# A change to a kernel

A Trainium2 kernel in Tile. Each change is traced through the code before it is run; then its result is given, and at the end why.

## The inputs

From the reference program:

~~~python
D_MODEL = 2048
BATCH = 1
SEQ = 512
DEPTH = 2
DEC_BATCH = 8
DEC_SEQ = 8
PAST_LEN = 4096
PAGE_SIZE = 128
D_MIX = D_MODEL
POOL_WIDTH = D_MIX // 2
POOL_WINDOWS = (2, 4, 8, 16)
POOL_GROUPS = len(POOL_WINDOWS)
POOL_GROUP_DIM = POOL_WIDTH // POOL_GROUPS
POOL_BUF = max(POOL_WINDOWS) - 1
RET_WIDTH = D_MIX - POOL_WIDTH
RET_HEADS = 4
RET_DK = RET_WIDTH // RET_HEADS
RET_DV = RET_WIDTH // RET_HEADS
RET_CHUNK = 128
ROPE_BASE = 10000.0
PLE_DIM = 256
EPS = 1e-6
SPLITS = (POOL_WIDTH, 2 * POOL_WIDTH, 2 * POOL_WIDTH + RET_HEADS * RET_DK,
          2 * POOL_WIDTH + 2 * RET_HEADS * RET_DK, 2 * POOL_WIDTH + 2 * RET_HEADS * RET_DK + RET_WIDTH)
IN_COLS = 2 * POOL_WIDTH + 2 * RET_HEADS * RET_DK + 2 * RET_WIDTH
kernel_name = "hybrid_pool_retention_decoder_step"
_drawn_inputs = setup_inputs
def setup_inputs(seed: int = 0) -> dict:
    key = jax.random.key(seed)
    ks = jax.random.split(key, 20)
    f32 = jnp.float32
    nrm = lambda k, shape, s: jax.random.normal(k, shape, f32) * s
    return {
        "x_prompt": nrm(ks[0], (BATCH, SEQ, D_MODEL), 1.0),
        "x_sample": nrm(ks[1], (DEC_BATCH, DEC_SEQ, D_MODEL), 1.0),
        "state_ret": nrm(ks[2], (DEPTH, DEC_BATCH, RET_HEADS, RET_DK, RET_DV), 0.5),
        "state_pool": nrm(ks[3], (DEPTH, DEC_BATCH, POOL_BUF, POOL_WIDTH), 1.0),
        "p_prompt": nrm(ks[4], (DEPTH, BATCH, SEQ, PLE_DIM), 1.0),
        "p_sample": nrm(ks[5], (DEPTH, DEC_BATCH, DEC_SEQ, PLE_DIM), 1.0),
        "w_in": nrm(ks[6], (DEPTH, D_MODEL, IN_COLS), D_MODEL ** -0.5),
        "w_pool": nrm(ks[7], (DEPTH, POOL_GROUPS, POOL_GROUP_DIM, POOL_GROUP_DIM), POOL_GROUP_DIM ** -0.5),
        "pool_scale": 1.0 + nrm(ks[8], (DEPTH, POOL_WIDTH), 0.02),
        "w_out": nrm(ks[9], (DEPTH, D_MIX, D_MODEL), D_MIX ** -0.5),
        "pre_g": 1.0 + nrm(ks[10], (DEPTH, D_MODEL), 0.02),
        "post_g": 1.0 + nrm(ks[11], (DEPTH, D_MODEL), 0.02),
        "w_ple": nrm(ks[12], (DEPTH, PLE_DIM, D_MODEL), PLE_DIM ** -0.5),
        "ple_g": 1.0 + nrm(ks[13], (DEPTH, D_MODEL), 0.02),
        "w_ple_gate": nrm(ks[14], (DEPTH, D_MODEL, D_MODEL), D_MODEL ** -0.5),
        "b_ple_gate": nrm(ks[15], (DEPTH, D_MODEL), 0.02),
    }
def setup_inputs(seed=0):
    import zlib
    import numpy as np
    out = dict(_drawn_inputs(seed))
    spreads = {}
    factors = {'pool_scale': 12.669, 'post_g': 7.836, 'ple_g': 15.225, 'b_ple_gate': 8.0}
    for name, (base, spread) in spreads.items():
        noise = np.random.default_rng([zlib.crc32(name.encode()), seed]).standard_normal(out[name].shape)
        drawn = base * np.exp(spread * noise) if base else spread * noise
        out[name] = __import__('jax').numpy.asarray(drawn.astype(out[name].dtype))
    for name, factor in factors.items():
        out[name] = (out[name] * factor).astype(out[name].dtype)
    return out
~~~

## The kernel

This version passes the check below. Parts that the changes do not touch are left out, as marked.

~~~python
from contextlib import ExitStack
import concourse.bass as bass
import concourse.tile as tile
from concourse import mybir
from concourse._compat import with_exitstack
F32 = mybir.dt.float32
F32R = mybir.dt.float32r
I32 = mybir.dt.int32
AF = mybir.ActivationFunctionType
ALU = mybir.AluOpType
PSUM = bass.MemoryType.PSUM
P = 128
L = 2
KT = 16
NP = 512
NB = 8
NS = 8
NT = NP + NB * NS
HN = NT // 2
NH = 4
DK = 256
WINDOWS = (2, 4, 8, 16)
BUF = 15
SEG = BUF + NS
EW = BUF + NP + NB * SEG
EPS = 1e-6
HB = 32
def halves(ap):
    return ap.rearrange("p (a b) -> p a b", a=2)
@with_exitstack
def decoder_kernel(ctx: ExitStack, tc: tile.TileContext, a, decay8):
# ... lines 32 to 38 stand in the diff
        return sb.tile(list(shape), dt, tag=f"m{i}", name=f"m{i}", bufs=1)
    class Ring:
        def __init__(self, first, n):
            self.first, self.n, self.i = first, n, 0
        def tile(self, shape=(P, NT), dt=F32):
            t = slot(self.first + self.i, shape, dt)
            self.i = (self.i + 1) % self.n
            return t
    def tmp():
        return buf("tmp")
    def load_const(name, shape):
        t = sb.tile(shape, F32, name="c_" + name)
        nc.sync.dma_start(out=t, in_=a[name])
        return t
    ones = sb.tile([P, P], F32, name="ones")
    nc.vector.memset(ones, 1.0)
    def dram(name, n=KT):
        return [tc.dram_tile([P, NT], F32, name=f"{name}{i}") for i in range(n)]
    x_dram, m_dram = dram("x"), [dram(f"m{l}") for l in range(L)]
    ple_dram = [dram(f"ple{l}") for l in range(L)]
    gate_dram = [dram(f"gate{l}") for l in range(L)]
    proj_dram = [dram(f"proj{l}", 48) for l in range(L)]
    def split(hi, lo, src, scale=None):
        if scale is None:
            nc.scalar.copy(hi, src)
            nc.vector.tensor_tensor(out=lo, in0=src, in1=hi.bitcast(F32), op=ALU.subtract)
        else:
            nc.scalar.activation(hi, src, AF.Copy, scale=scale)
            nc.vector.scalar_tensor_tensor(
                out=lo, in0=src, scalar=scale, in1=hi.bitcast(F32), op0=ALU.mult, op1=ALU.subtract
            )
    def load_weights(src):
        raw = buf("raw", (P, 16, P))
        nc.sync.dma_start(out=raw, in_=src)
        return raw
    def split_part(src):
        hi = buf("wh", (P, 4, P), F32R)
        lo = buf("wl", (P, 4, P), F32R)
        split(hi, lo, src)
        return hi, lo
    def split_weights(raw, first, n):
        parts = [split_part(raw[:, c:c + 4]) for c in range(first, first + n, 4)]
        return [(parts[k // 4][0][:, k % 4], parts[k // 4][1][:, k % 4]) for k in range(n)]
    def mm3(out, wh, wl, xh, xl, start, stop, **kw):
        nc.tensor.matmul(out, wh, xh, start=start, stop=False, **kw)
# ... lines 84 to 94 stand in the diff
                for h in range(2):
                    nc.tensor.matmul(
                        acc[:, h, :HN], u, v[:, h * HN:(h + 1) * HN],
                        start=(i == 0 and passno == 0), stop=(i == n - 1 and passno == 2),
                    )
        return acc[:, :, :HN]
    def operands(xs):
        ops = {n: [] for n in ("b11", "t1", "t2", "t3", "t4", "b21", "b22")}
        for j in range(4):
            x1, x2 = xs(2 * j), xs(2 * j + 1)
            b11, b12 = x1[:, :HN], x1[:, HN:]
            b21, b22 = x2[:, :HN], x2[:, HN:]
            o = slot(j, (P, 2, HN), F32R)
            split(o[:, 0], o[:, 1], b11)
            ops["b11"].append((o[:, 0], o[:, 1]))
            t12 = tmp()
            nc.vector.tensor_tensor(out=t12[:, :HN], in0=b12, in1=b11, op=ALU.subtract)
            nc.vector.tensor_tensor(out=t12[:, HN:], in0=b22, in1=t12[:, :HN], op=ALU.subtract)
            t34 = tmp()
            nc.vector.tensor_tensor(out=t34[:, :HN], in0=b22, in1=b12, op=ALU.subtract)
            nc.vector.tensor_tensor(out=t34[:, HN:], in0=b21, in1=t12[:, HN:], op=ALU.subtract)
            for base, src, n1, n2 in ((4, t12, "t1", "t2"), (12, t34, "t3", "t4"), (20, x2, "b21", "b22")):
                hi, lo = slot(base + 2 * j, (P, NT), F32R), slot(base + 2 * j + 1, (P, NT), F32R)
                split(hi, lo, src)
                ops[n1].append((hi[:, :HN], lo[:, :HN]))
                ops[n2].append((hi[:, HN:], lo[:, HN:]))
        return ops
    def unit(raw, ops, d0, d1, first):
        a11, a12, a21, a22 = (raw[:, 4 * i:4 * i + 4] for i in range(4))
        def combine(x, y, op, eng):
            s = buf("S", (P, 4, P))
            eng.tensor_tensor(out=s, in0=x, in1=y, op=op)
            return s
        def product(out, w, xs, start):
            wh, wl = split_part(w)
            for j, (xh, xl) in enumerate(xs):
                mm3(out, wh[:, j], wl[:, j], xh, xl, start and j == 0, j == 3, skip_group_check=True)
        def put(dst, src):
            if first:
                nc.scalar.copy(dst, src)
            else:
                nc.vector.tensor_tensor(out=dst, in0=dst, in1=src, op=ALU.add)
        def add(dst, src):
            nc.vector.tensor_tensor(out=dst, in0=dst, in1=src, op=ALU.add)
        acc = acc_tile()
        p, q = acc[:, 0, :HN], acc[:, 1, :HN]
        c11, c12, c21, c22 = d0[:, :HN], d0[:, HN:], d1[:, :HN], d1[:, HN:]
# ... lines 142 to 165 stand in the diff
    def rsqrt(out, sums, n):
        v, t = tmp(), tmp()
        nc.vector.tensor_scalar(halves(v), sums, 1.0 / n, EPS, op0=ALU.mult, op1=ALU.add)
        nc.vector.tensor_scalar(out.bitcast(I32), v.bitcast(I32), 1, None, op0=ALU.logical_shift_right)
        nc.vector.tensor_scalar(out.bitcast(I32), out.bitcast(I32), -1.0, float(0x5F3759DF), op0=ALU.mult, op1=ALU.add)
        for _ in range(3):
            nc.vector.scalar_tensor_tensor(out=t, in0=out, scalar=-0.5, in1=out, op0=ALU.mult, op1=ALU.mult)
            nc.vector.tensor_tensor(out=t, in0=t, in1=v, op=ALU.mult)
            nc.vector.scalar_tensor_tensor(out=out, in0=t, scalar=1.5, in1=out, op0=ALU.add, op1=ALU.mult)
    def square_into(acc, src, first):
        if first:
            nc.scalar.activation(acc, src, AF.Square)
        else:
            sq = tmp()
            nc.scalar.activation(sq if src.shape == sq.shape else halves(sq), src, AF.Square)
            nc.gpsimd.tensor_tensor(out=acc, in0=acc, in1=sq, op=ALU.add)
    vec = {n: load_const(n, [P, L, KT]) for n in ("pre_g", "post_g", "ple_g", "b_gate")}
    vec["pool_scale"] = load_const("pool_scale", [P, L, 8])
    consts = {}
# ... lines 185 to 192 stand in the diff
        for b in range(NB):
            bg, r = divmod(b, 4)
            rows = slice(32 * r, 32 * r + 32)
            s0 = s0_ring.tile((P, 2, DK))
            nc.sync.dma_start(out=s0, in_=a["state_ret"][l, b, h].rearrange("(t p) e -> p t e", p=P))
            for dt in range(2):
                nc.tensor.matmul(po_s[rows, bg], qrep[:, dt, b * 32:b * 32 + 32], s0[:, dt], start=(dt == 0), stop=(dt == 1))
            sp = bank((P, 2, DK))
            for dt in range(2):
                nc.tensor.matmul(sp[:, dt], kst[rows, bg, dt * P:(dt + 1) * P], vst[rows, bg], start=True, stop=True)
            nc.vector.scalar_tensor_tensor(out=s0, in0=s0, scalar=decay8[h], in1=sp, op0=ALU.mult, op1=ALU.add)
            nc.sync.dma_start(out=a["new_ret_s"][l, b, h].rearrange("(t p) e -> p t e", p=P), in_=s0)
    pairs = []
    for h in range(NH):
        pairs += [8 + h, 12 + h, 16 + h, 20 + h]
    groups = (3, 2, 1, 0)
    for g in groups:
        pairs += [g, 4 + g]
# ... lines 211 to 217 stand in the diff
            nc.scalar.activation(t, t, AF.Copy, scale=vec["pre_g"][:, l, k:k + 1])
            return t
# ... lines 220 to 226 stand in the diff
                i = 28 + 2 * (k - 8)
                hi, lo = slot(i, (P, NT), F32R), slot(i + 1, (P, NT), F32R)
                split(hi, lo, t, scale=vec["pre_g"][:, l, k:k + 1])
                r2.append((hi, lo))
            rB = buf("long")
            rsqrt(rB, bcast_sum(ss), KT * P)
            cos, sin = buf("long"), buf("long")
            nc.sync.dma_start(out=cos, in_=a["cos"])
            nc.sync.dma_start(out=sin, in_=a["sin"])
            nc.vector.tensor_tensor(out=cos, in0=cos, in1=rB, op=ALU.mult)
# ... lines 237 to 279 stand in the diff
            nc.gpsimd.tensor_tensor(out=x[0], in0=x[0], in1=u[1], op=ALU.subtract)
            nc.gpsimd.tensor_tensor(out=x[1], in0=x[1], in1=u[0], op=ALU.add)
# ... lines 282 to 288 stand in the diff
                yield g
        def split_prompt(x):
            out = []
            for t in x:
                hi, lo = b_ring.tile((P, NP), F32R), b_ring.tile((P, NP), F32R)
                split(hi, lo, t[:, :NP])
                out.append((hi, lo))
            return out
        def by_batch(t):
            return t.rearrange("p d (b t) -> p (d b) t", t=NS)
# ... lines 299 to 305 stand in the diff
            st = buf("u", (P, 2, 256))
            rep = st.rearrange("p d (b r t) -> p (d b) r t", r=4, t=NS)
            top, low = (slice(0, 2), slice(2, 4)) if hi_at == (0, 1) else (slice(0, 4, 2), slice(1, 4, 2))
            both = [P, 16, 2, NS]
            nc.scalar.copy(hi, t)
            hb = by_batch(hi.bitcast(F32)).unsqueeze(2).broadcast_to(both)
            nc.scalar.copy(rep[:, :, top], hb)
            nc.vector.tensor_tensor(out=rep[:, :, low], in0=by_batch(t).unsqueeze(2).broadcast_to(both), in1=hb, op=ALU.subtract)
            tp = bank((P, 2, DK))
            for bg in range(2):
                for dt in range(2):
                    nc.tensor.transpose(tp[:, bg, dt * P:(dt + 1) * P], st[:, dt, bg * P:(bg + 1) * P], consts["ident"])
            out = buf("u", (P, 2, DK), F32R)
            nc.scalar.copy(out, tp)
            return out
        def token_major(x, scale=None):
            out = []
            for j2 in range(2):
                tp = bank((P, 2, DK))
                for j in range(2):
                    for dt in range(2):
                        c = (2 * j2 + j) * P
                        nc.tensor.transpose(tp[:, j, dt * P:(dt + 1) * P], x[dt][:, c:c + P], consts["ident"])
# ... lines 329 to 337 left out
        def head(h):
            ident = consts["ident"]
            mask = buf("mask", (P, 640))
            nc.sync.dma_start(out=mask, in_=a["mask_p"][:, h])
            q = rotary(8 + h)
            qs = split_prompt(q)
            qd = sample_part(q, "qdec_s", h)
            qrep = buf("u", (P, 2, 256))
            nc.scalar.copy(
                qrep.rearrange("p d (b r t) -> p (d b) r t", r=4, t=NS),
                by_batch(qd).unsqueeze(2).broadcast_to([P, 16, 4, NS]),
            )
            k = rotary(12 + h)
            ks = split_prompt(k)
            kst = sample_rows(sample_part(k, "kdec_s", h), (0, 2))
            v = [rot_ring.tile() for _ in range(2)]
            for i, t in enumerate(columns(16 + h)):
                nc.vector.tensor_tensor(out=v[i], in0=t, in1=rB, op=ALU.mult)
            vt = token_major(v)
            vc = buf("smp", (P, 2, 64))
            for e in range(2):
                nc.scalar.copy(vc[:, e], v[e][:, NP:])
            vst = sample_rows(vc, (0, 1))
            tp = bank((P, 512))
            for dt in range(2):
# ... lines 363 to 369 stand in the diff
                sp = bank((P, 512))
                for dt in range(2):
                    mm3(sp[:, :n], ks[dt][0][:, j * P:(j + 1) * P], ks[dt][1][:, j * P:(j + 1) * P],
                        qs[dt][0][:, c0:], qs[dt][1][:, c0:], dt == 0, dt == 1)
                m0 = c0 - j * P + P
                sm = tmp()
                nc.vector.tensor_tensor(out=sm[:, :n], in0=sp[:, :n], in1=mask[:, m0:m0 + n], op=ALU.mult)
                sth, stl = st_ring.tile((P, NP), F32R), st_ring.tile((P, NP), F32R)
                split(sth[:, :n], stl[:, :n], sm[:, :n])
                for e in range(2):
                    mm3(po[:, e, c0:], vt[j][0][:, e * P:(e + 1) * P], vt[j][1][:, e * P:(e + 1) * P],
                        sth[:, :n], stl[:, :n], j == 0, j == 3)
            o = [rot_ring.tile() for _ in range(2)]
            for e in range(2):
                nc.scalar.copy(o[e][:, :NP], po[:, e])
            pss = bank((P, 512))
            for dt in range(2):
                nc.tensor.matmul(pss[:64, :64], k[dt][:, NP:], q[dt][:, NP:], start=(dt == 0), stop=(dt == 1))
            sts = buf("sts", (64, 64))
            nc.vector.tensor_tensor(out=sts, in0=pss[:64, :64], in1=consts["mask_s"][:, h], op=ALU.mult)
            pot = bank((P, 2, 64))
            for e in range(2):
# ... lines 392 to 398 stand in the diff
            pot = bank((P, 2, 2, P))
            for e in range(2):
                for bg in range(2):
                    nc.tensor.transpose(pot[:, e, bg], osb[:, bg, e * P:(e + 1) * P], ident)
            for e in range(2):
                os = o[e][:, NP:].rearrange("p (b t) -> p b t", t=NS)
                new = pot[:, e].rearrange("p g (b r t) -> p (g b) r t", r=4, t=NS)[:, :, 0]
                nc.vector.tensor_tensor(out=os, in0=os, in1=new, op=ALU.add)
            sq, sq2 = tmp(), tmp()
            nc.scalar.activation(sq, o[0], AF.Square)
            nc.scalar.activation(sq2, o[1], AF.Square)
            nc.gpsimd.tensor_tensor(out=sq, in0=sq, in1=sq2, op=ALU.add)
            ro = tmp()
            rsqrt(ro, bcast_sum(sq), DK)
            for e in range(2):
                nc.vector.tensor_tensor(out=o[e], in0=o[e], in1=ro, op=ALU.mult)
            kt = token_major(k, scale=consts["kdec"][:, h])
            sf = bank((P, 2, DK))
            for dt in range(2):
                for j in range(4):
                    mm3(sf[:, dt], kt[j][0][:, dt * P:(dt + 1) * P], kt[j][1][:, dt * P:(dt + 1) * P],
# ... lines 420 to 423 left out
            for i, g in enumerate(silu_gates(20 + h)):
                nc.vector.tensor_tensor(out=o[i], in0=o[i], in1=g, op=ALU.mult)
                nc.sync.dma_start(out=m_dram[l][8 + 2 * h + i], in_=o[i])
        def pool_group(g):
# ... lines 428 to 431 left out
            es = buf("u", (P, 2, NB, SEG))
            nc.sync.dma_start(out=es, in_=a["state_pool"][l, :, 2 * g:2 * g + 2])
            xs = []
            for i, t in enumerate(columns(g)):
                e = buf("d", (P, BUF + NP))
                nc.vector.memset(e[:, :BUF], 0.0)
                nc.vector.tensor_tensor(out=e[:, BUF:], in0=t[:, :NP], in1=rB[:, :NP], op=ALU.mult)
                nc.vector.tensor_tensor(
                    out=es[:, i, :, BUF:], in0=t[:, NP:].rearrange("p (b s) -> p b s", s=NS),
                    in1=rB[:, NP:].rearrange("p (b s) -> p b s", s=NS), op=ALU.mult,
                )
                nc.scalar.copy(npool[:, i, 0], e[:, NP:NP + BUF])
                nc.scalar.copy(npool[:, i, 1:], es[:, i, :, NS:])
                s, ss, sh = e, es[:, i], 1
                while sh < w:
                    n = tmp()[:, :BUF + NP]
                    m = buf("es", (P, NB, SEG))
                    lo = 2 * sh - 1
                    nc.gpsimd.tensor_tensor(out=n[:, lo:], in0=s[:, lo:], in1=s[:, sh - 1:BUF + NP - sh], op=ALU.add)
                    nc.gpsimd.tensor_tensor(out=m[:, :, lo:], in0=ss[:, :, lo:], in1=ss[:, :, sh - 1:SEG - sh], op=ALU.add)
                    s, ss, sh = n, m, 2 * sh
                p = tmp()
                nc.vector.tensor_tensor(out=p[:, :16], in0=s[:, BUF:BUF + 16], in1=consts["invcnt"][:, g], op=ALU.mult)
                nc.vector.tensor_tensor(out=p[:, :16], in0=p[:, :16], in1=e[:, BUF:BUF + 16], op=ALU.subtract)
                nc.vector.scalar_tensor_tensor(
                    out=p[:, 16:NP], in0=s[:, BUF + 16:], scalar=1.0 / w, in1=e[:, BUF + 16:], op0=ALU.mult, op1=ALU.subtract
                )
                nc.vector.scalar_tensor_tensor(
                    out=p[:, NP:].rearrange("p (b s) -> p b s", s=NS), in0=ss[:, :, BUF:], scalar=1.0 / w,
                    in1=es[:, i, :, BUF:], op0=ALU.mult, op1=ALU.subtract,
                )
                hi, lo = buf("u", (P, NT), F32R), buf("u", (P, NT), F32R)
                split(hi, lo, p)
                xs.append((hi, lo))
            nc.sync.dma_start(out=a["new_pool"][l, :, 2 * g:2 * g + 2], in_=npool)
# ... lines 467 to 473 stand in the diff
                    out=halves(y), in0=acc, scalar=vec["pool_scale"][:, l, kt:kt + 1], in1=halves(gate),
                    op0=ALU.mult, op1=ALU.mult,
                )
                nc.sync.dma_start(out=m_dram[l][kt], in_=y)
        for h in range(NH):
            head(h)
        out_ops = operands(mix_loader(l, 8))
        for g in groups:
            pool_group(g)
# ... lines 483 to 516 stand in the diff
            pp.append((hi, lo))
        ssp = buf("long")
        for c8 in range(2):
            raw = load_weights(a["w_ple"][l, :, c8 * 8:(c8 + 1) * 8].rearrange("p c k n -> p (c k) n"))
            w = split_weights(raw, 0, 16)
            for c in range(8):
                ct = c8 * 8 + c
                acc = gemm(w[2 * c:2 * c + 2], pp)
                t = tmp()
                nc.scalar.activation(halves(t), acc, AF.Copy, scale=vec["ple_g"][:, l, ct:ct + 1])
                if ct == 0:
                    nc.scalar.activation(halves(ssp), acc, AF.Square)
                else:
                    square_into(ssp, acc, False)
                nc.sync.dma_start(out=ple_dram[l][ct], in_=t)
        def residual(first):
# ... lines 533 to 539 stand in the diff
                )
                nc.gpsimd.tensor_tensor(out=m, in0=m, in1=xr, op=ALU.add)
                return m
            return xs
# ... lines 544 to 583 stand in the diff
        state = in_first(l, raws)
        ops = in_phase(l, raws, *state)
        out_phase(l, raws, ops)
def _tables(np):
    f = np.float32
    half = DK // 2
    inv = (10000.0 ** (-(np.arange(half, dtype=f) / f(half))).astype(np.float64)).astype(f)
    pos = np.concatenate([np.arange(NP), 4096 + np.tile(np.arange(NS), NB)]).astype(f)
    ang = (inv[:, None] * pos[None, :]).astype(np.float64)
    lg = np.log(f(1.0) - f(2.0) ** (f(-5.0) - np.arange(NH, dtype=f))).astype(np.float64)
    sc = DK ** -0.5
    p = np.arange(P)
    d = (np.arange(640) - P)[None, :] - p[:, None]
    mask = np.where(d[:, None] >= 0, np.exp(np.maximum(d, 0)[:, None] * lg[None, :, None]) * sc, 0.0)
    tok = np.arange(64)
    t, b = tok % NS, tok // NS
    ds = t[None, :] - t[:, None]
    ok = (b[None, :] == b[:, None]) & (ds >= 0)
# ... lines 602 to 609 stand in the diff
        "cos": np.cos(ang), "sin": np.sin(ang), "ident": np.eye(P),
        "kdec": kdec, "qdec_s": qdec_s, "kdec_s": kdec_s,
        "mask_s": mask_s, "mask_p": mask, "invcnt": invcnt,
    }
    return {k: np.ascontiguousarray(v.astype(f)) for k, v in tables.items()}, [float(np.exp(NS * g)) for g in lg]
def kernel(x_prompt, x_sample, state_ret, state_pool, p_prompt, p_sample, w_in, w_pool, pool_scale, w_out,
           pre_g, post_g, w_ple, ple_g, w_ple_gate, b_ple_gate):
    import numpy as np
    import concourse.bacc as bacc
    from concourse.bass_utils import run_bass_kernel_spmd
    def cols(w):
        l, k, c = w.shape
        return np.asarray(w).reshape(l, k // P, P, c // P, P).transpose(0, 3, 2, 1, 4)
    def strassen(w):
        l, k, c = w.shape
        w = np.asarray(w).reshape(l, k // (8 * P), 4, 2, P, c // (2 * P), 2, P)
        return w.transpose(0, 1, 5, 4, 6, 3, 2, 7).reshape(l, k // (8 * P), c // (2 * P), P, 16, P)
    def per_channel(v):
        return np.asarray(v).reshape(L, -1, P).transpose(2, 0, 1)
    arrays, decay8 = _tables(np)
    x = np.concatenate([np.asarray(x_prompt).reshape(NP, -1), np.asarray(x_sample).reshape(NB * NS, -1)])
    p = np.concatenate([np.asarray(p_prompt).reshape(L, NP, -1), np.asarray(p_sample).reshape(L, NB * NS, -1)], axis=1)
    sp = np.asarray(state_pool).reshape(L, NB, BUF, 8, P).transpose(0, 4, 3, 1, 2)
    sp = np.concatenate([sp, np.zeros(sp.shape[:-1] + (NS,), sp.dtype)], axis=-1)
    arrays.update(
        x=x.T.reshape(KT, P, NT).transpose(1, 0, 2),
        p=p.transpose(0, 2, 1).reshape(L, 2, P, NT).transpose(0, 2, 1, 3),
        state_ret=np.asarray(state_ret),
        state_pool=sp.reshape(L, P, 8, NB * SEG),
        w_in1=strassen(w_in)[:, 0],
        w_in2=np.asarray(w_in).reshape(L, 2, 8, P, 24, 2, P)[:, 1].transpose(0, 3, 2, 4, 1, 5).reshape(L, 24, P, 16, P),
        w_out=strassen(w_out)[:, ::-1], w_gate=strassen(w_ple_gate),
        w_ple=cols(w_ple).transpose(0, 2, 1, 3, 4),
        w_pool=np.asarray(w_pool).reshape(L, 4, 2, P, DK).transpose(0, 1, 3, 2, 4),
        pre_g=per_channel(pre_g), post_g=per_channel(post_g), ple_g=per_channel(ple_g),
        b_gate=per_channel(b_ple_gate), pool_scale=per_channel(pool_scale),
    )
    arrays = {k: np.ascontiguousarray(v) for k, v in arrays.items()}
    outs = {
        "y": (P, KT, NT), "new_ret_p": (L, NH, DK, DK), "new_ret_s": (L, NB, NH, DK, DK), "new_pool": (L, P, 8, 9, BUF),
    }
    nc = bacc.Bacc("TRN2", target_bir_lowering=False, num_devices=1, dynamic_dma_scratch_size=1024)
    aps = {k: nc.dram_tensor("in_" + k, v.shape, mybir.dt.from_np(v.dtype), kind="ExternalInput").ap() for k, v in arrays.items()}
    aps.update({k: nc.dram_tensor("out_" + k, s, F32, kind="ExternalOutput").ap() for k, s in outs.items()})
# ... lines 654 to 656 left out
    y = np.asarray(r["out_y"]).transpose(2, 1, 0).reshape(NT, KT * P)
    pool = np.asarray(r["out_new_pool"]).transpose(0, 3, 4, 2, 1).reshape(L, 9, BUF, 8 * P)
    return (
        np.ascontiguousarray(y[:NP]).reshape(1, NP, KT * P),
        np.ascontiguousarray(y[NP:]).reshape(NB, NS, KT * P),
        np.asarray(r["out_new_ret_p"]).reshape(L, 1, NH, DK, DK),
# ... lines 663 to 666 left out
~~~

## The check

Each version is built for the chip and then run in the instruction-level simulator with its race detector on. The run must end, and the outputs must be finite and agree with the reference within bounds. A version can fail by a data race, a semaphore race, a deadlock, NaN or inf, wrong values, a read of memory that it has not written, or a refusal by the build. The simulator fills memory that was never written with NaN and refuses most reads of bytes that still belong to an earlier tile. Tile gives a tile its slot at its first write; tiles of one tag take their slots in the order in which the code first writes them, while other ready work may be reordered; a deadlock over slots is found when the kernel is built.

## Change 1, to the kernel above

~~~diff
--- before.py
+++ after.py
@@ -32,7 +32,7 @@
     nc = tc.nc
     sb = ctx.enter_context(tc.tile_pool(name="sb", bufs=1))
     ps = ctx.enter_context(tc.tile_pool(name="ps", bufs=2, space=PSUM))
-    BUFS = {"raw": 2, "wh": 4, "wl": 4, "S": 3, "long": 5, "tmp": 9, "d": 4, "part": 4, "u": 8, "g": 2, "smp": 2, "es": 2}
+    BUFS = {"raw": 2, "wh": 4, "wl": 4, "S": 4, "long": 5, "tmp": 6, "d": 5, "part": 4, "x": 4, "u": 6, "g": 2, "smp": 2, "es": 2}
     def buf(tag, shape=(P, NT), dt=F32):
         return sb.tile(list(shape), dt, tag=tag, name=tag, bufs=BUFS.get(tag, 1))
     def slot(i, shape=(P, NT), dt=F32):
@@ -84,11 +84,13 @@
         nc.tensor.matmul(out, wh, xl, start=False, stop=False, **kw)
         nc.tensor.matmul(out, wl, xh, start=False, stop=stop, **kw)
     def acc_tile():
-        return ps.tile([P, 2, 512], F32, tag="acc", name="acc", bufs=3)
+        return ps.tile([P, 2, 512], F32, tag="acc", name="acc", bufs=2)
+    def mix_tile():
+        return ps.tile([P, 2, 512], F32, tag="po", name="po", bufs=1)
     def bank(shape):
         return ps.tile(list(shape), F32, tag="pb", name="pb", bufs=2)
-    def gemm(w, xs):
-        acc = acc_tile()
+    def gemm(w, xs, new=acc_tile):
+        acc = new()
         n = len(w)
         for i, ((wh, wl), (xh, xl)) in enumerate(zip(w, xs)):
             for passno, (u, v) in enumerate(((wh, xh), (wh, xl), (wl, xh))):
@@ -142,24 +144,35 @@
         s1 = combine(a21, a22, ALU.add, nc.gpsimd)
         product(p, a11, ops["b11"], True)
         put(c11, p)
+        yield
         product(q, s1, ops["t1"], True)
         s2 = combine(s1, a11, ALU.subtract, nc.vector)
+        s4 = combine(a12, s2, ALU.subtract, nc.vector)
         product(p, s2, ops["t2"], False)
         put(c12, p)
         s3 = combine(a11, a21, ALU.subtract, nc.gpsimd)
+        r = bank((P, HN))
+        product(r, a12, ops["b21"], True)
+        add(c11, r)
         product(p, s3, ops["t3"], False)
         put(c22, p)
         add(c22, q)
+        yield
         product(p, a22, ops["t4"], False)
         put(c21, p)
-        s4 = combine(a12, s2, ALU.subtract, nc.vector)
         product(q, s4, ops["b22"], False)
         add(c12, q)
-        r = bank((P, HN))
-        product(r, a12, ops["b21"], True)
-        add(c11, r)
+    def run_units(units):
+        prev = None
+        for u in units:
+            next(u)
+            if prev:
+                next(prev, None)
+            next(u)
+            prev = u
+        next(prev, None)
     def bcast_sum(src):
-        t = acc_tile()
+        t = mix_tile()
         for h in range(2):
             nc.tensor.matmul(t[:, h, :HN], ones, src[:, h * HN:(h + 1) * HN], start=True, stop=True)
         return t[:, :, :HN]
@@ -185,8 +198,8 @@
     def load_tables():
         consts["ident"] = load_const("ident", [P, P])
         consts["kdec"] = load_const("kdec", [P, NH, 4])
-        consts["qdec_s"] = load_const("qdec_s", [P, NH, 64])
-        consts["kdec_s"] = load_const("kdec_s", [P, NH, 64])
+        consts["qdec_s"] = load_const("qdec_s", [P, NH, NS])
+        consts["kdec_s"] = load_const("kdec_s", [P, NH, NS])
         consts["mask_s"] = load_const("mask_s", [64, NH, 64])
         consts["invcnt"] = load_const("invcnt", [P, 4, 16])
     def retention_state(l, h, s0_ring, qrep, kst, vst, po_s):
@@ -211,7 +224,7 @@
     def in_first(l, raws):
         ss = buf("long") if l == 0 else stats["ss"]
         def xs(k):
-            t = buf("u")
+            t = buf("x")
             nc.sync.dma_start(out=t, in_=a["x"][:, k] if l == 0 else x_dram[k])
             if l == 0:
                 square_into(ss, t, k == 0)
@@ -220,7 +233,7 @@
         def rest():
             r2 = []
             for k in range(8, KT):
-                t = buf("u")
+                t = buf("x")
                 nc.sync.dma_start(out=t, in_=a["x"][:, k] if l == 0 else x_dram[k])
                 if l == 0:
                     square_into(ss, t, False)
@@ -237,43 +250,47 @@
             nc.vector.tensor_tensor(out=sin, in0=sin, in1=rB, op=ALU.mult)
             return r2, rB, cos, sin
         ops = operands(xs)
-        for i, pr in enumerate(pairs):
-            nxt = [("in1", p) for p in pairs[i + 1:]] + [("in2", p) for p in pairs]
-            for kind, p in nxt[:2]:
-                if (kind, p) not in raws:
-                    raws[kind, p] = load_weights(a["w_" + kind][l, p])
-            d0, d1 = buf("d"), buf("d")
-            unit(raws.pop(("in1", pr)), ops, d0, d1, True)
-            nc.sync.dma_start(out=proj_dram[l][2 * pr], in_=d0)
-            nc.sync.dma_start(out=proj_dram[l][2 * pr + 1], in_=d1)
-            if i == 3:
-                if l == 0:
-                    load_tables()
+        out = []
+        keys = [("in1", p) for p in pairs] + [("in2", p) for p in pairs[:2]]
+        def step(i, pr):
+            fetch(l, raws, keys[i:i + 2])
+            d = buf("d"), buf("d")
+            yield from unit(raws.pop(("in1", pr)), ops, d[0], d[1], True)
+            fetch(l, raws, keys[i + 2:i + 3])
+            for c in range(2):
+                nc.sync.dma_start(out=proj_dram[l][2 * pr + c], in_=d[c])
+            if i == 3 and l == 0:
+                load_tables()
             if i == 15:
-                out = rest()
-        return out
+                out.append(rest())
+        run_units(step(i, pr) for i, pr in enumerate(pairs))
+        return out[0]
+    def fetch(l, raws, keys):
+        for key in keys:
+            if key not in raws:
+                src = {"in1": "w_in1", "in2": "w_in2", "out": "w_out", "gate": "w_gate"}[key[0]]
+                ap = a[src][l]
+                for i in key[1:]:
+                    ap = ap[i]
+                raws[key] = load_weights(ap)
     def in_phase(l, raws, r2, rB, cos, sin):
         b_ring, st_ring, rot_ring, s0_ring = Ring(0, 12), Ring(12, 4), Ring(16, 8), Ring(24, 4)
         def columns(pr):
-            i = pairs.index(pr)
-            nxt = [("in2", p) for p in pairs[i + 1:i + 3]]
-            if len(nxt) < 2:
-                nxt += [("out", 0, 0), ("out", 0, 1)][:2 - len(nxt)]
+            keys = [("in2", p) for p in pairs] + [("out", 0, 0), ("out", 0, 1)]
+            i = keys.index(("in2", pr))
             raw = raws.pop(("in2", pr))
             for c in range(2):
                 t = buf("part")
                 nc.sync.dma_start(out=t, in_=proj_dram[l][2 * pr + c])
                 w = split_weights(raw, 8 * c, 8)
                 if c == 1:
-                    for key in nxt:
-                        if key not in raws:
-                            raws[key] = load_weights(a["w_in2"][l, key[1]] if key[0] == "in2" else a["w_out"][l, key[1], key[2]])
+                    fetch(l, raws, keys[i + 1:i + 3])
                 acc = gemm(w, r2)
                 nc.vector.tensor_tensor(out=halves(t), in0=acc, in1=halves(t), op=ALU.add)
                 yield t
         def rotary(pr):
             x = [rot_ring.tile() for _ in range(2)]
-            u = [tmp() for _ in range(2)]
+            u = [buf("d") for _ in range(2)]
             for i, t in enumerate(columns(pr)):
                 nc.vector.tensor_tensor(out=x[i], in0=t, in1=cos, op=ALU.mult)
                 nc.vector.tensor_tensor(out=u[i], in0=t, in1=sin, op=ALU.mult)
@@ -282,7 +299,7 @@
             return x
         def silu_gates(pr):
             for t in columns(pr):
-                g, sg = buf("g"), tmp()
+                g, sg = buf("g"), buf("d")
                 nc.vector.tensor_tensor(out=g, in0=t, in1=rB, op=ALU.mult)
                 nc.scalar.activation(sg, g, AF.Sigmoid)
                 nc.gpsimd.tensor_tensor(out=g, in0=g, in1=sg, op=ALU.mult)
@@ -299,7 +316,10 @@
         def sample_part(x, name, h):
             t = buf("smp", (P, 2, 64))
             for d in range(2):
-                nc.vector.tensor_tensor(out=t[:, d], in0=x[d][:, NP:], in1=consts[name][:, h], op=ALU.mult)
+                nc.vector.tensor_tensor(
+                    out=t[:, d].rearrange("p (b t) -> p b t", t=NS), in0=x[d][:, NP:].rearrange("p (b t) -> p b t", t=NS),
+                    in1=consts[name][:, h].unsqueeze(1).broadcast_to([P, NB, NS]), op=ALU.mult,
+                )
             return t
         def sample_rows(t, hi_at):
             hi = buf("smph", (P, 2, 64), F32R)
@@ -363,7 +383,7 @@
                 nc.tensor.transpose(tp[:64, dt * P:(dt + 1) * P], vc[:, dt], ident)
             vs = buf("vs", (64, DK))
             nc.scalar.copy(vs, tp[:64, :DK])
-            po = acc_tile()
+            po = mix_tile()
             for j in range(4):
                 c0 = min(j, 2) * P
                 n = NP - c0
@@ -392,7 +412,7 @@
                 nc.tensor.matmul(pot[:, e], vs[:, e * P:(e + 1) * P], sts, start=True, stop=True)
             for e in range(2):
                 nc.scalar.copy(o[e][:, NP:], pot[:, e])
-            po_s = acc_tile()[:, 0].rearrange("p (g e) -> p g e", g=2)
+            po_s = mix_tile()[:, 0].rearrange("p (g e) -> p g e", g=2)
             retention_state(l, h, s0_ring, qrep, kst, vst, po_s)
             osb = buf("u", (P, 2, DK))
             nc.scalar.copy(osb, po_s)
@@ -467,7 +487,7 @@
             wh, wl = buf("wh", (P, 2, DK), F32R), buf("wl", (P, 2, DK), F32R)
             split(wh, wl, wraw)
             for c, gate in enumerate(silu_gates(4 + g)):
-                acc = gemm([(wh[:, i, c * P:(c + 1) * P], wl[:, i, c * P:(c + 1) * P]) for i in range(2)], xs)
+                acc = gemm([(wh[:, i, c * P:(c + 1) * P], wl[:, i, c * P:(c + 1) * P]) for i in range(2)], xs, mix_tile)
                 kt = 2 * g + c
                 y = buf("d")
                 nc.vector.scalar_tensor_tensor(
@@ -483,34 +503,34 @@
         return out_ops
     def mix_loader(l, first):
         def xs(k):
-            t = buf("u")
+            t = buf("x")
             nc.sync.dma_start(out=t, in_=m_dram[l][first + k])
             return t
         return xs
-    def out_phase(l, raws, ops):
+    def out_phase(l, raws, ops_out):
         mo = [None] * KT
-        seq = [("out", g, p) for g in range(2) for p in range(8)]
         ssm = buf("long")
-        for n, key in enumerate(seq):
-            _, g, p = key
-            if n == 8:
-                ops = operands(mix_loader(l, 0))
-            for nk in seq[n:n + 2]:
-                if nk not in raws:
-                    raws[nk] = load_weights(a["w_out"][l, nk[1], nk[2]])
+        keys = [("out", g, p) for g in range(2) for p in range(8)]
+        ops = {0: ops_out}
+        def out_step(n, g, p):
             cts = (2 * p, 2 * p + 1)
+            if g not in ops:
+                ops[g] = operands(mix_loader(l, 0))
+            fetch(l, raws, keys[n:n + 2])
             if g == 0:
                 for ct in cts:
                     mo[ct] = slot(28 + ct)
-            unit(raws.pop(key), ops, mo[cts[0]], mo[cts[1]], g == 0)
+            yield from unit(raws.pop(keys[n]), ops[g], mo[cts[0]], mo[cts[1]], g == 0)
+            fetch(l, raws, keys[n + 2:n + 3])
             if g:
                 for ct in cts:
                     square_into(ssm, mo[ct], ct == 0)
+        run_units(out_step(n, *key[1:]) for n, key in enumerate(keys))
         rM = buf("long")
         rsqrt(rM, bcast_sum(ssm), KT * P)
         pp = []
         for k in range(2):
-            t = buf("u")
+            t = buf("x")
             nc.sync.dma_start(out=t, in_=a["p"][l, :, k])
             hi, lo = buf("d", (P, NT), F32R), buf("d", (P, NT), F32R)
             split(hi, lo, t)
@@ -533,7 +553,7 @@
             def xs(k):
                 kt = first + k
                 m = mo[kt]
-                xr = buf("u")
+                xr = buf("x")
                 nc.sync.dma_start(out=xr, in_=a["x"][:, kt] if l == 0 else x_dram[kt])
                 nc.vector.scalar_tensor_tensor(
                     out=m, in0=m, scalar=vec["post_g"][:, l, kt:kt + 1], in1=rM, op0=ALU.mult, op1=ALU.mult
@@ -544,40 +564,43 @@
         if l < L - 1:
             stats["ss"] = buf("long")
         rP = buf("long")
-        seq = [("gate", g, p) for g in range(2) for p in range(8)]
+        keys = [("gate", g, p) for g in range(2) for p in range(8)]
         after = [("in1", p) for p in pairs[:2]] if l < L - 1 else []
-        for n, key in enumerate(seq):
-            _, g, p = key
-            if p == 0:
-                ops = operands(residual(8 * g))
-            for nk in (seq + after)[n:n + 2]:
-                if nk not in raws:
-                    raws[nk] = load_weights(a["w_gate"][l, nk[1], nk[2]] if nk[0] == "gate" else a["w_in1"][l + 1, nk[1]])
+        gate_ops = {}
+        def gate_step(n, g, p):
             cts = (2 * p, 2 * p + 1)
-            if g == 0:
-                d = [buf("d") for _ in cts]
-                unit(raws.pop(key), ops, d[0], d[1], True)
+            if g not in gate_ops:
+                gate_ops[g] = operands(residual(8 * g))
+            fetch(l, raws, keys[n:n + 2])
+            d = [buf("part" if g else "d") for ct in cts]
+            if g:
                 for ct, t in zip(cts, d):
+                    nc.sync.dma_start(out=t, in_=gate_dram[l][ct])
+            yield from unit(raws.pop(keys[n]), gate_ops[g], d[0], d[1], g == 0)
+            if n + 2 < len(keys):
+                fetch(l, raws, keys[n + 2:n + 3])
+            else:
+                fetch(l + 1, raws, after[n + 2 - len(keys):n + 3 - len(keys)])
+            for ct, t in zip(cts, d):
+                if g:
+                    gated(ct, t)
+                else:
                     nc.sync.dma_start(out=gate_dram[l][ct], in_=t)
-                if p == 1:
-                    rsqrt(rP, bcast_sum(ssp), KT * P)
-                continue
-            d = [buf("part") for _ in cts]
-            for ct, t in zip(cts, d):
-                nc.sync.dma_start(out=t, in_=gate_dram[l][ct])
-            unit(raws.pop(key), ops, d[0], d[1], False)
-            for ct, t in zip(cts, d):
-                nc.scalar.activation(t, t, AF.Sigmoid, bias=vec["b_gate"][:, l, ct:ct + 1])
-                pl = buf("u")
-                nc.sync.dma_start(out=pl, in_=ple_dram[l][ct])
-                nc.vector.tensor_tensor(out=pl, in0=pl, in1=rP, op=ALU.mult)
-                nc.vector.tensor_tensor(out=pl, in0=pl, in1=t, op=ALU.mult)
-                nc.gpsimd.tensor_tensor(out=mo[ct], in0=mo[ct], in1=pl, op=ALU.add)
-                if l == L - 1:
-                    nc.sync.dma_start(out=a["y"][:, ct], in_=mo[ct])
-                else:
-                    nc.sync.dma_start(out=x_dram[ct], in_=mo[ct])
-                    square_into(stats["ss"], mo[ct], ct == 0)
+            if n == 1:
+                rsqrt(rP, bcast_sum(ssp), KT * P)
+        def gated(ct, t):
+            nc.scalar.activation(t, t, AF.Sigmoid, bias=vec["b_gate"][:, l, ct:ct + 1])
+            pl = buf("x")
+            nc.sync.dma_start(out=pl, in_=ple_dram[l][ct])
+            nc.vector.tensor_tensor(out=pl, in0=pl, in1=rP, op=ALU.mult)
+            nc.vector.tensor_tensor(out=pl, in0=pl, in1=t, op=ALU.mult)
+            nc.gpsimd.tensor_tensor(out=mo[ct], in0=mo[ct], in1=pl, op=ALU.add)
+            if l == L - 1:
+                nc.sync.dma_start(out=a["y"][:, ct], in_=mo[ct])
+            else:
+                nc.sync.dma_start(out=x_dram[ct], in_=mo[ct])
+                square_into(stats["ss"], mo[ct], ct == 0)
+        run_units(gate_step(n, *key[1:]) for n, key in enumerate(keys))
     stats = {}
     raws = {("in1", p): load_weights(a["w_in1"][0, p]) for p in pairs[:1]}
     for l in range(L):
@@ -602,8 +625,8 @@
     mask_s = np.where(ok[:, None], np.exp(np.maximum(ds, 0)[:, None] * lg[None, :, None]) * sc, 0.0)
     kdec = np.exp((NP - 1 - (p[:, None, None] + P * np.arange(4)[None, None, :])) * lg[None, :, None]) * sc
     ones = np.ones((P, 1, 1))
-    qdec_s = ones * np.exp((t + 1)[None, :] * lg[:, None])[None]
-    kdec_s = ones * (np.exp((NS - 1 - t)[None, :] * lg[:, None]) * sc)[None]
+    qdec_s = ones * np.exp((t[:NS] + 1)[None, :] * lg[:, None])[None]
+    kdec_s = ones * (np.exp((NS - 1 - t[:NS])[None, :] * lg[:, None]) * sc)[None]
     w = np.array(WINDOWS)
     invcnt = ones * (1.0 / np.minimum(np.arange(16)[None, :] + 1, w[:, None]))[None]
     tables = {
~~~

### Trace

1. Hunks in order.
- `BUFS`: S 3→4, tmp 9→6, d 4→5, new x 4, u 8→6.
- PSUM: tag acc 3→2, new tag po 1, `gemm` takes `new`.
- `unit` becomes a generator with two yields; r and s4 move earlier; `run_units` staggers the units.
- `bcast_sum` uses po. `qdec_s` and `kdec_s` shrink to `[P, NH, NS]`.
- Loads of x, m, p, ple move from u to x.
- `in_first` uses `step` and `fetch`; `columns` uses `fetch`; the temporaries of `rotary` and `silu_gates` move to d.
- `sample_part` broadcasts. po and po_s, and the pool-group gemm, use po.
- `out_phase` and the gate loop become steps. The tables are cut to `t[:NS]`.

2. PSUM. acc is 2×2 banks, po 1×2, pb 2×1: 8 banks, as before (3×2+2). r is 288 fp32, inside one bank.

3. SBUF bytes per partition. The change: S +2048, tmp −6912, d +2304, x +9216, u −4608, tables −2×896: net +256. Total: m0..m43 44×2304=101376; raw 16384; wh and wl 16384; S 8192; long 11520; tmp 13824; d 11520; part 9216; x 9216; u 13824; g 4608; smp 1024; es 1472; smph 512; mask 2560; sts 256; vs 1024; ones 512; vec 576; ident 512; kdec 64; the two tables 256; mask_s 1024; invcnt 256. Sum 226112. npool, whose allocation is left out, holds at least 2·9·15·4=1080: 227192. The Trainium skill's SBUF page gives 224 KiB, 229376; less the 1024 of `dynamic_dma_scratch_size` leaves 228352. About 1160 bytes remain, unless an unseen tag takes them.

4. `run_units` by hand. u0 part 1, u0 part 2; u1 part 1, u0 end, u1 part 2; u2 part 1, u1 end, u2 part 2; after the loop, u23's end. Every step reaches two yields through `yield from`, so the bare `next(u)` calls never exhaust one, and the ending call has default None.

5. Arithmetic inside a unit. p takes a11·b11 (start), then s2·t2, s3·t3, a22·t4; q takes s1·t1 (start), then s4·b22. `put(c22, p)` and `add(c22, q)` stand before the second yield, so q holds only s1·t1 there. `add(c12, q)` follows the s4 product. Could the other unit's start matmuls between these clear q's bits? The PSUM page limits the clearing to the bank written by the starting matmul; u1 uses the other acc tile, and r is in pb. The sums survive. acc: u2 first writes after u0's end, so two tiles suffice.

6. S ring. Order s1, s2, s4, s3, next s1. When u1's s1 is written, u0's s1 has its readers (product q, s2) earlier in the code. s4 of u0 lives into its end; u1's s2 is only written after it. Four slots close this.

7. raw has 2 slots. Step 1 calls `fetch(l, raws, keys[1:3])`, loading raw2 while u0 still has to read a22 of raw0. Is that a cycle? raw2 waits for u0's a22 split; that split needs raw0 and a wh slot, and u1's part 1 needs raw1. Neither needs raw2. Middle trip: raw13 waits for u11's end; u12's part 1 needs raw12, freed by u10's end. Last trip: step 23 fetches in2 of pairs[0], waiting for u22's end; step 23's finish fetches keys[25]. The wait has an exit each time.

8. wh order around this: u1.a11, then u0.a22, u0.s4. u0's two take slots beside u1.a11 in a ring of 4; no release depends on a later unit. d: two units hold 4 of 5. In gate group 1, part holds 2+2 of 4.

9. Boundary n=8 in `out_phase`. `operands(mix_loader(l, 0))` is traced before u7's end, which reads t4 (m12..m19) and b22 (m20..m27) of the old operands. New writes of m12 and above wait for u7's end. Does u7's end need anything they block? It needs raw7, wh and wl slots and its own acc and mo. u8.a11's split comes first in wh, but needs only raw8 and a slot. No true dependency leads back.

10. Do the held inputs choke u8's part 1? Each x2_j is held for m20 and above: before x1_3, three are held and x1_3 is the fourth x. Then x1_3 frees for x2_3. tmp: t34_0..2 held, t12_3, t34_3 make 5 of 6. Even this would resolve once u7 ends. If ACT followed code order strictly, the blocked m12 copy would stand before u7's a22 split and close a loop; but other ready work may be reordered past a write without a slot, so u7's split is issued first. This rests on the stated scheduling behaviour.

11. Gate boundary n=8. `residual(8)` edits mo[8..15] in place, which u7 does not touch; xr is transient in x. The part loads read `gate_dram[l][0]` and `[1]`, stored at u0's finish. rP is written at n=1's finish and first read at u8's finish. The gated mo[ct] updates come after the operand splits read them.

12. Prefetch indices. n=14 gives `after[0:1]`, n=15 `after[1:2]`, fetched at l+1; at the last layer `after` is empty and the loop body never indexes layer 2. `fetch` indexes in2 by p, out and gate by g then p, matching the array shapes.

13. `rest()` at i==15 now runs after u16's part 1. It writes m28..m43, untouched by input operands (highest 20+6+1=27), and uses po for its sum. `load_tables` still precedes the heads. Its result reaches the caller through `out[0]`.

14. ssm and stats["ss"]: finishes occur in n order, so ct==0 is the first write in each.

15. po with one buffer. In `head`, po is copied into o before po_s is written; po_s goes to osb before `bcast_sum(sq)`. In a pool group, c=1 waits for c=0's y. `columns` uses acc, so nothing nests.

16. u and tmp. Head: qrep, kst, vst live with one or two transient: at most 5 of 6. Pool group: es with hi0, lo0, then hi1, lo1 once es has had its last read: at most 5 visible; lines 428 to 431 are left out and might add. `rsqrt` in head: sq, sq2, ro, v, t are at most 5 of 6. `rotary` holds 2 of d; `pp` holds 4 of 5.

17. `sample_part`. Token column is b·8+t; `[:, h]` gives [P, 8], unsqueezed to [P, 8, 8] with t last. Table `t[:NS]` is 0..7, so values equal the former ones. Both inputs are SBUF on VectorE, both starting at partition 0.

18. Engine legality. PSUM is read only by `nc.scalar.copy` and `nc.vector.tensor_tensor`; the GpSimd combines read raw and S in SBUF, in accord with the PSUM page's ban on GpSimd access.

19. Weighing. No fault follows from the printed lines. The riskiest new access is the operand rewrite at n=8 while u7 still has t4 and b22 to read; u7's end depends on nothing in that rewrite, and its release orders the write. Residual risks are the narrow SBUF margin and unseen u users. The forecast is a pass.

Verdict before the run: it passes the check (chance of passing: 83 in 100).

### Result

The version passed the check.

## Why change 1 passed

A near version read memory that it had not written, or went out of bounds:

~~~text
RuntimeError: Attempt to read data for sbuf tensor d_516 (id: 83) accessed memory that's uninitialized
~~~

From that version to this one:

~~~diff
--- before.py
+++ after.py
@@ -165,14 +165,11 @@
     def run_units(units):
         prev = None
-        for make, done in units:
-            u = make()
+        for u in units:
             next(u)
             if prev:
-                next(prev[0], None)
-                prev[1]()
+                next(prev, None)
             next(u)
-            prev = u, done
-        next(prev[0], None)
-        prev[1]()
+            prev = u
+        next(prev, None)
     def bcast_sum(src):
         t = mix_tile()
@@ -256,20 +253,16 @@
         out = []
         keys = [("in1", p) for p in pairs] + [("in2", p) for p in pairs[:2]]
-        def units():
-            for i, pr in enumerate(pairs):
-                d = buf("d"), buf("d")
-                def make():
-                    fetch(l, raws, keys[i:i + 2])
-                    return unit(raws.pop(("in1", pr)), ops, d[0], d[1], True)
-                def done():
-                    fetch(l, raws, keys[i + 2:i + 3])
-                    for c in range(2):
-                        nc.sync.dma_start(out=proj_dram[l][2 * pr + c], in_=d[c])
-                    if i == 3 and l == 0:
-                        load_tables()
-                    if i == 15:
-                        out.append(rest())
-                yield make, done
-        run_units(units())
+        def step(i, pr):
+            fetch(l, raws, keys[i:i + 2])
+            d = buf("d"), buf("d")
+            yield from unit(raws.pop(("in1", pr)), ops, d[0], d[1], True)
+            fetch(l, raws, keys[i + 2:i + 3])
+            for c in range(2):
+                nc.sync.dma_start(out=proj_dram[l][2 * pr + c], in_=d[c])
+            if i == 3 and l == 0:
+                load_tables()
+            if i == 15:
+                out.append(rest())
+        run_units(step(i, pr) for i, pr in enumerate(pairs))
         return out[0]
     def fetch(l, raws, keys):
@@ -520,23 +513,18 @@
         keys = [("out", g, p) for g in range(2) for p in range(8)]
         ops = {0: ops_out}
-        def out_units():
-            for n, key in enumerate(keys):
-                _, g, p = key
-                cts = (2 * p, 2 * p + 1)
-                def make():
-                    if g not in ops:
-                        ops[g] = operands(mix_loader(l, 0))
-                    fetch(l, raws, keys[n:n + 2])
-                    if g == 0:
-                        for ct in cts:
-                            mo[ct] = slot(28 + ct)
-                    return unit(raws.pop(key), ops[g], mo[cts[0]], mo[cts[1]], g == 0)
-                def done():
-                    fetch(l, raws, keys[n + 2:n + 3])
-                    if g:
-                        for ct in cts:
-                            square_into(ssm, mo[ct], ct == 0)
-                yield make, done
-        run_units(out_units())
+        def out_step(n, g, p):
+            cts = (2 * p, 2 * p + 1)
+            if g not in ops:
+                ops[g] = operands(mix_loader(l, 0))
+            fetch(l, raws, keys[n:n + 2])
+            if g == 0:
+                for ct in cts:
+                    mo[ct] = slot(28 + ct)
+            yield from unit(raws.pop(keys[n]), ops[g], mo[cts[0]], mo[cts[1]], g == 0)
+            fetch(l, raws, keys[n + 2:n + 3])
+            if g:
+                for ct in cts:
+                    square_into(ssm, mo[ct], ct == 0)
+        run_units(out_step(n, *key[1:]) for n, key in enumerate(keys))
         rM = buf("long")
         rsqrt(rM, bcast_sum(ssm), KT * P)
@@ -580,34 +568,25 @@
         after = [("in1", p) for p in pairs[:2]] if l < L - 1 else []
         gate_ops = {}
-        def gate_units():
-            for n, key in enumerate(keys):
-                _, g, p = key
-                cts = (2 * p, 2 * p + 1)
-                d = []
-                def make():
-                    if g not in gate_ops:
-                        gate_ops[g] = operands(residual(8 * g))
-                    fetch(l, raws, keys[n:n + 2])
-                    for ct in cts:
-                        if g == 0:
-                            d.append(buf("d"))
-                        else:
-                            d.append(buf("part"))
-                            nc.sync.dma_start(out=d[-1], in_=gate_dram[l][ct])
-                    return unit(raws.pop(key), gate_ops[g], d[0], d[1], g == 0)
-                def done():
-                    if n + 2 < len(keys):
-                        fetch(l, raws, keys[n + 2:n + 3])
-                    else:
-                        fetch(l + 1, raws, after[n + 2 - len(keys):n + 3 - len(keys)])
-                    if g == 0:
-                        for ct, t in zip(cts, d):
-                            nc.sync.dma_start(out=gate_dram[l][ct], in_=t)
-                        if p == 1:
-                            rsqrt(rP, bcast_sum(ssp), KT * P)
-                    else:
-                        for ct, t in zip(cts, d):
-                            gated(ct, t)
-                yield make, done
+        def gate_step(n, g, p):
+            cts = (2 * p, 2 * p + 1)
+            if g not in gate_ops:
+                gate_ops[g] = operands(residual(8 * g))
+            fetch(l, raws, keys[n:n + 2])
+            d = [buf("part" if g else "d") for ct in cts]
+            if g:
+                for ct, t in zip(cts, d):
+                    nc.sync.dma_start(out=t, in_=gate_dram[l][ct])
+            yield from unit(raws.pop(keys[n]), gate_ops[g], d[0], d[1], g == 0)
+            if n + 2 < len(keys):
+                fetch(l, raws, keys[n + 2:n + 3])
+            else:
+                fetch(l + 1, raws, after[n + 2 - len(keys):n + 3 - len(keys)])
+            for ct, t in zip(cts, d):
+                if g:
+                    gated(ct, t)
+                else:
+                    nc.sync.dma_start(out=gate_dram[l][ct], in_=t)
+            if n == 1:
+                rsqrt(rP, bcast_sum(ssp), KT * P)
         def gated(ct, t):
             nc.scalar.activation(t, t, AF.Sigmoid, bias=vec["b_gate"][:, l, ct:ct + 1])
@@ -622,5 +601,5 @@
                 nc.sync.dma_start(out=x_dram[ct], in_=mo[ct])
                 square_into(stats["ss"], mo[ct], ct == 0)
-        run_units(gate_units())
+        run_units(gate_step(n, *key[1:]) for n, key in enumerate(keys))
     stats = {}
     raws = {("in1", p): load_weights(a["w_in1"][0, p]) for p in pairs[:1]}
~~~

The easiest place to break is the finish of a unit, which now runs after the next unit has started. `run_units` calls `next(u)` on the new unit and only then `next(prev, None)`, so each finish must still see its own tiles and index. The rule comes from Python, as the code uses it: a closure reads a variable when it is called, while each call of a generator function has its own arguments and locals. In `step(i, pr)`, `d = buf("d"), buf("d")` and `i` belong to one call, and `yield from unit(...)` keeps them until `in_=d[c]` stores them.

In the near version, `make` and `done` shared the `i`, `pr` and `d` of the one running `units()`. Advancing it rebound them before `prev[1]()`. The finish of unit 0 then read unit 1's tiles, where only `put(c11, p)` had been written to `d[0]` and nothing to `d[1]`. The message, an uninitialized read of `d_516`, fits. The input loop's store is the likely place, since the message does not name the instruction. `gate_units` had the same fault, and `out_units` shared `n`, `g` and `cts`. `out_step` and `gate_step` bind these per call.

On a chip. No chip run of this version is shown, and a pass in the simulator leaves that open.

The trace in hindsight. No single step decided it. Steps 4, 5 and 7 correctly traced the stagger, the accumulators and the raw slots. No step asked which `i` and `d` a delayed finish sees, and the riskiest place named in step 19 was another one.

Step 18 is false twice. "PSUM is read only by `nc.scalar.copy` and `nc.vector.tensor_tensor`": `nc.scalar.activation(halves(t), acc, ...)`, `tensor_scalar` in `rsqrt` and `scalar_tensor_tensor` with `in1=sp` read it too. "the GpSimd combines read raw and S": s1 and s3 read only raw; the VectorE combines read S.

Step 10 is false where it says "Then x1_3 frees for x2_3": `t34[:, :HN]` subtracts `b12` of `x1` from `b22` of `x2`, so x1_3 stays held until x2_3 is loaded. With x2_0 to x2_2 and x1_3 in the four slots of `x`, x2_3 waits for u7's end, which depends on none of them.

The byte sums recount. Steps 3 and 16 rested on left-out lines, step 10 on scheduler reordering; the pass settles that the tiles fit and the build finds no slot deadlock.

To carry over. When a change delays the finishing code of one loop trip until after the next trip has begun, check that every tile and index it uses is bound per trip, and is not a closure variable that the advanced loop has already rebound.
